# A change to a kernel

A Trainium2 kernel in Tile for eight cores. Each change is traced through the code before it is run; then its result is given, and at the end why.

## The inputs

From the reference program:

~~~python
D_MODEL = 1024
BATCH = 1
SEQ = 512
DEPTH = 1
MLA_HEADS = 8
MLA_Q_LORA = 256
MLA_KV_LORA = 256
MLA_NOPE = 64
MLA_ROPE = 32
MLA_V = 64
ROPE_THETA = 10000.0
DIL_PAIRS = ((128, 1), (512, 4), (2048, 16))
DIL_GROUPS = 3
DIL_HEADS_PER_GROUP = 4
DIL_HEAD_DIM = 128
DIL_HEADS = DIL_GROUPS * DIL_HEADS_PER_GROUP
MEM_LEN = 256
MEM_HEADS = 4
MEM_HEAD_DIM = 128
D_FF = 2816
N_BRANCHES = 3
Q_BLOCK = 128
EPS = 1e-5
ALPHA = (2 * DEPTH) ** 0.25
BETA = (8 * DEPTH) ** -0.25
MLA_OUT = MLA_HEADS * MLA_V
DIL_OUT = DIL_HEADS_PER_GROUP * DIL_HEAD_DIM
DIL_QKV = 3 * DIL_HEADS * DIL_HEAD_DIM
MEM_OUT = MEM_HEADS * MEM_HEAD_DIM
GATE_COLS = N_BRANCHES * D_MODEL
IN_SPLITS = (MLA_Q_LORA, MLA_KV_LORA, MLA_ROPE, DIL_QKV, MEM_OUT, GATE_COLS)
IN_COLS = MLA_Q_LORA + MLA_KV_LORA + MLA_ROPE + DIL_QKV + MEM_OUT + GATE_COLS
kernel_name = "hybrid_gated_mla_dilated_mem_encoder"
_first_inputs = setup_float32
_narrow_inputs = setup_float32
~~~

The reference program's inputs, by name, type and shape, before any split over the cores:

~~~text
x: bfloat16 [1, 512, 1024]
mem: bfloat16 [1, 256, 1024]
w_in: bfloat16 [1, 1024, 8736]
mla_q_norm: bfloat16 [1, 256]
mla_kv_norm: bfloat16 [1, 256]
w_uq: bfloat16 [1, 256, 768]
w_ukv: bfloat16 [1, 256, 1024]
w_mem_kv: bfloat16 [1, 1024, 1024]
w_br_mla: bfloat16 [1, 512, 1024]
w_br_dil: bfloat16 [1, 512, 1024]
w_br_mem: bfloat16 [1, 512, 1024]
w_o: bfloat16 [1, 1024, 1024]
ffn1_w_gate: bfloat16 [1, 1024, 2816]
ffn1_w_up: bfloat16 [1, 1024, 2816]
ffn1_w_down: bfloat16 [1, 2816, 1024]
ffn2_w_gate: bfloat16 [1, 1024, 2816]
ffn2_w_up: bfloat16 [1, 1024, 2816]
ffn2_w_down: bfloat16 [1, 2816, 1024]
ln1_g: bfloat16 [1, 1024]
ln1_b: bfloat16 [1, 1024]
ln2_g: bfloat16 [1, 1024]
ln2_b: bfloat16 [1, 1024]
ln3_g: bfloat16 [1, 1024]
ln3_b: bfloat16 [1, 1024]
~~~

## The kernel

This version passes the check below. Parts that the changes do not touch are left out, as marked.

~~~python
import contextlib
import numpy as np
import ml_dtypes
import concourse.bass as bass
from concourse import mybir
BF = mybir.dt.bfloat16
F32, FR = mybir.dt.float32, mybir.dt.float32r
I32 = mybir.dt.int32
AF = mybir.ActivationFunctionType
OP = mybir.AluOpType
AX = mybir.AxisListType
GROUPS = [list(range(8))]
ALPHA = 2.0 ** 0.25
EPS = 1e-5
CORE = ("core_a", "core_b", "hbm")
def input_shard_spec():
    return {
        "ffn1_w_gate": (None, None, CORE),
        "ffn1_w_up": (None, None, CORE),
        "ffn1_w_down": (None, CORE, None),
        "ffn2_w_gate": (None, None, CORE),
        "ffn2_w_up": (None, None, CORE),
        "ffn2_w_down": (None, CORE, None),
        "w_uq": (None, None, CORE),
        "w_ukv": (None, None, CORE),
    }
def _rope():
    pos = np.arange(512, dtype=np.float32)
    inv = (1.0 / (10000.0 ** (np.arange(0, 32, 2, dtype=np.float32) / 32))).astype(np.float32)
    ang = pos[:, None] * inv[None, :]
    cos, sin = np.cos(ang).T, np.sin(ang).T
    return np.concatenate([cos, cos, -sin, sin], 0).astype(np.float32)
# ... lines 33 to 35 left out
    scale = np.float32(96.0 ** -0.5)
# ... lines 37 to 55 left out
    sl = (2.0 ** (-8.0 * np.arange(1, 13, dtype=np.float32) / 12)).reshape(3, 4)
# ... lines 57 to 61 left out
def kernel(tc, ins, outs):
    nc = tc.nc
    V, S, G, PE, SP = nc.vector, nc.scalar, nc.gpsimd, nc.tensor, nc.sync
# ... lines 65 to 75 left out
    SYNC = mybir.DependencyInfo(mybir.DependencyClass.Sync, mybir.DependencyReason.DATA)
    with contextlib.ExitStack() as es:
        W = es.enter_context(tc.sbuf_pool(name="wts", bufs=1))
        A = es.enter_context(tc.sbuf_pool(name="acts", bufs=1))
        T = es.enter_context(tc.sbuf_pool(name="tmp", bufs=2))
        P = es.enter_context(tc.psum_pool(name="ps", bufs=1))
        es.enter_context(tc.manual_schedule())
        def mmp(shape=(128, 512), dt=F32, name="mm"):
            return P.tile(list(shape), dt, name=name, tag="mm", bufs=4)
        def accp(shape=(128, 512), dt=F32, name="acc"):
            return P.tile(list(shape), dt, name=name, tag="acc", bufs=2)
        def tpp(shape=(128, 1024), dt=BF, name="tp"):
            return P.tile(list(shape), dt, name=name, tag="tp", bufs=1)
        def stp(shape=(128, 512), dt=F32, name="st"):
            return P.tile(list(shape), dt, name=name, tag="st", bufs=1)
        def mm(o, lhsT, rhs, start, stop, **k):
            return PE.matmul(o, lhsT=lhsT, rhs=rhs, start=start, stop=stop, **k)
        def evac(eng, o, i, scale=None):
            if eng == "V":
                if scale is None:
                    return V.tensor_copy(o, i)
                return V.tensor_scalar(out=o, in0=i, scalar1=scale, scalar2=None, op0=OP.mult)
            if scale is None:
                return S.copy(o, i)
            return S.activation(o, i, AF.Copy, scale=scale)
        wsrc = W.tile([128, 512], BF, name="wsrc")
        V.memset(wsrc[:], 1.0)
        epst = W.tile([128, 1], F32, name="epst")
        V.memset(epst[:], EPS)
        def preload(func):
            d = T.tile([128, 1], F32, name="preload")
            S.activation(d[:], epst[:], func)
        def warm(n, cols=512):
            ps = mmp(name="warm")
            for i in range(n):
                mm(ps[:, :cols], wsrc[:, 0:128], wsrc[:, :cols], True, True)
        hold = []
        def load(o, i, **k):
            d = SP.dma_start(out=o, in_=i, **k)
            while hold:
                tc.add_manual_dep(d.ins, hold.pop().ins.name, SYNC)
            return d
        kp = "(k p) f -> p k f"
        x_nat = W.tile([128, 4, 1024], BF, name="x_nat", tag="xw")
        xv = ins["x"][0].rearrange("(t p) d -> p t d", p=128)
        wg1 = W.tile([128, 8, 352], BF, name="wg1", tag="wg")
        wu1 = W.tile([128, 8, 352], BF, name="wu1", tag="wu")
        cst = W.tile([128, 3, 128], BF, name="cst")
        ident, ones_d, ones_c = (cst[:, i, :] for i in range(3))
# ... lines 125 to 138 left out
        def load_down(i):
            wd = W.tile([128, 3, 1024], BF, name=f"wd{i}", tag="wd")
            src = ins[f"ffn{i}_w_down"][0]
            load(wd[:, 0:2, :], src[0:256, :].rearrange("(m p) d -> p m d", p=128))
            load(wd[0:96, 2, :], src[256:352, :])
            return wd
        wd1 = load_down(1)
        load(cst[:, 1:3, :], consts_d[:, 1:3, :])
        xo_nat = A.tile([64, 1024], BF, name="xo_nat")
        load(xo_nat[:], ins["x"][0].rearrange("(j r) d -> r j d", r=8)[bass.ds(pid, 1), :, :])
        eyea = W.tile([128, 128], F32, name="eyea")
        load(eyea[:], eyea_d[:])
        lnt = W.tile([128, 6, 8], BF, name="lnt")
        ln_nat = W.tile([48, 128], BF, name="ln_nat")
        win = ins["w_in"][0].rearrange("(k p) c -> p k c", k=8)
        wdil = W.tile([128, 8, 9, 128], BF, name="wdil", tag="dw")
        dilv = win[:, :, 544:5152].rearrange("p k (g h c) -> p k g h c", g=9, h=4)
        def load_dil(*gs):
            for g in gs:
                load(wdil[:, :, g, :], dilv[:, :, g, bass.ds(head, 1), :])
# ... lines 159 to 162 left out
        rs_in = [A.tile([128, 8, 8, 32], BF, name=f"rsin{h}") for h in range(2)]
        rs_out = [A.tile([128, 8, 8, 32], BF, name=f"rsout{h}") for h in range(2)]
        h1own = A.tile([128, 2, 8, 32], BF, name="h1own")
        h1all = A.tile([128, 2, 8, 8, 32], BF, name="h1all")
        CH = ((0, 32), (32, 64))
        h2own = [A.tile([128, 8, b - a], BF, name=f"h2own{a}") for a, b in CH]
# ... lines 169 to 171 left out
        c_own = A.tile([128, 5, 64], BF, name="c_own")
        c_all = A.tile([128, 8, 5, 64], BF, name="c_all")
        g_in = [A.tile([128, 8, 3, 32], BF, name=f"g_in{c}") for c in range(2)]
        g_all = [A.tile([128, 8, 3, 32], BF, name=f"g_all{c}") for c in range(2)]
        x_in = [A.tile([128, 8, 3, 32], BF, name=f"x_in{c}") for c in range(2)]
        x_all = [A.tile([128, 8, 3, 32], BF, name=f"x_all{c}") for c in range(2)]
        f_in = [A.tile([128, 256], BF, name=f"f_in{a}") for a, b in CH]
# ... lines 179 to 181 left out
        sems = list(cc.sems)
        def xchg(o, i, acquire=None, **kw):
            sem = sems.pop(0)
            inc = cc.remote_dma_broadcast_einops(o, i, remote_sem=sem, **kw)
            cc.wait_inc(sem, inc, acquire=[o if acquire is None else acquire])
        xT = W.tile([128, 8, 2, 8, 32], BF, name="xT", tag="xtw")
        def transpose_x(t, hs=(0, 1)):
            for h in hs:
                tp = P.tile([128, 4, 16, 8], BF, name="tpx", tag=("acc", "tp", "st", "acc")[2 * (t % 2) + h], bufs=(2, 1, 1, 2)[2 * (t % 2) + h])
                for d in range(4):
                    PE.transpose(tp[:, d], x_nat[:, t, 128 * (4 * h + d):128 * (4 * h + d) + 128], ident)
                evac("VS"[(h + t) % 2], xT[:, 4 * h:4 * h + 4, t // 2, :, 16 * (t % 2):16 * (t % 2) + 16].rearrange("p d r j -> p d j r"), tp[:])
        class Ffn:
            def __init__(f, n, rhs, wg, wu, wd, rin, rout):
                f.n, f.rhs, f.w, f.wd, f.rin, f.rout = n, rhs, (wg, wu), wd, rin, rout
                f.hT = T.tile([128, 3, 8 * n], BF, name="hT")
                f.vv = []
            def gates(f):
# ... lines 200 to 205 left out
                for m in range(3):
                    k = 128 if m < 2 else 96
                    th = T.tile([128, 8 * f.n], F32, name="th")
                    S.activation(th[:k], f.ps[m][:k, 0, :], AF.Tanh, scale=0.5)
                    vv = T.tile([128, 8 * f.n], F32, name="vv", bufs=3)
                    V.scalar_tensor_tensor(out=vv[:k], in0=th[:k], scalar=1.0, in1=f.ps[m][:k, 0, :], op0=OP.add, op1=OP.mult)
                    f.vv.append(vv)
            def up(f, m, act=True):
                k = 128 if m < 2 else 96
                ps = f.ps[m]
                for dt in range(8):
                    mm(ps[:k, 1, :], f.w[1][:, dt, 128 * m:128 * m + k], f.rhs(dt), dt == 0, dt == 7)
                if act:
                    f.act(m)
            def up_all(f):
                for d0 in (0, 4):
                    for m in range(3):
                        k = 128 if m < 2 else 96
                        for dt in range(d0, d0 + 4):
                            mm(f.ps[m][:k, 1, :], f.w[1][:, dt, 128 * m:128 * m + k], f.rhs(dt), dt == 0, dt == 7)
                for m in range(3):
                    f.act(m)
            def act(f, m):
                k = 128 if m < 2 else 96
                V.tensor_tensor(out=f.hT[:k, m, :], in0=f.vv[m][:k], in1=f.ps[m][:k, 1, :], op=OP.mult)
            def down(f, engs, mids={}):
                def part(ps, c, o, ms):
                    for m in ms:
                        k = 128 if m < 2 else 96
                        mm(ps[:, o, :, :], f.wd[:k, m, 128 * c:128 * c + 128], f.hT[:k, m, :], m == 0, m == 2)
# ... lines 236 to 251 left out
                return last
        def rs_start(res, nd=8, pool=None):
            acc = (pool or accp)((128, nd, 32))
            mm(acc[:], eyea[:], res, True, False)
            return acc
        def rs_sum(acc, rout, start=False):
            for r in range(8):
                mm(acc[:], ident, rout[:, r], start and r == 0, r == 7)
        def rs_tree(rout, res):
            t4 = T.tile([128, 4, 8, 32], F32, name="t4", tag="sb", bufs=1)
            y = T.tile([128, 8, 32], F32, name="yt", bufs=1)
            def half(eng, d):
                for o, a, b in ((t4[:, :, d], rout[:, 0:4, d], rout[:, 4:8, d]), (t4[:, 0:2, d], t4[:, 0:2, d], t4[:, 2:4, d]), (t4[:, 0, d], t4[:, 0, d], t4[:, 1, d])):
                    eng.tensor_tensor(out=o, in0=a, in1=b, op=OP.add)
            def last():
                V.scalar_tensor_tensor(out=y[:], in0=res, scalar=ALPHA, in1=t4[:, 0], op0=OP.mult, op1=OP.add)
            return y, half, last
        class Ln:
            def __init__(f, idx, pieces=1):
                f.idx, f.n, f.np = idx, 32, 0
                f.t1 = T.tile([128, 8, 32], F32, name="ln_t1")
                f.ysq = T.tile([128, 8, 32], BF, name="ysq")
                f.ybf = T.tile([128, 8, 32], BF, name="ybf")
                f.nd = 8 // pieces
            def add(f, y, psum=True, eng=V):
                sl = slice(f.nd * f.np, f.nd * f.np + f.nd)
                f.np += 1
                f.y = y
                if psum:
                    V.tensor_copy(f.t1[:, sl], y)
                    f.y, y = f.t1[:], f.t1[:, sl]
                S.activation(f.ysq[:, sl], y, AF.Square)
                eng.tensor_copy(f.ybf[:, sl], y)
            def stats(f):
                f.st = stp((128, 2, f.n))
                for k, src in enumerate((f.ybf, f.ysq)):
                    for dt in range(8):
                        mm(f.st[:, k, :], ones_d, src[:, dt, :], dt == 0, dt == 7)
            def finish(f, outv):
                f.part1()
                f.part2()
                f.scale()
                return f.shift(outv)
            def part1(f, pool=False):
                n = f.n
                var = T.tile([128, n], F32, name="var")
                musq = T.tile([128, n], F32, name="musq")
                f.rstd = T.tile([128, n], F32, name="rstd")
                parts = ((V, slice(0, 4)), (G, slice(4, 8))) if pool else ((V, slice(0, 8)),)
                S.activation(musq[:], f.st[:, 0, :], AF.Square)
                for i, (_, sl) in enumerate(parts):
                    V.tensor_tensor(out=f.t1[:, sl], in0=f.y[:, sl], in1=f.bc(f.st[:, 0, :])[:, sl], op=OP.subtract)
                    if i == 0:
                        V.scalar_tensor_tensor(out=var[:], in0=f.st[:, 1, :], scalar=EPS, in1=musq[:], op0=OP.add, op1=OP.subtract)
                S.activation(f.rstd[:], var[:], AF.Sqrt)
                for eng, sl in parts:
                    eng.tensor_tensor(out=f.t1[:, sl], in0=f.t1[:, sl], in1=f.gb(0)[:, sl], op=OP.mult)
            def part2(f):
                V.reciprocal(f.rstd[:], f.rstd[:])
            def bc(f, a):
                return a.unsqueeze(1).to_broadcast([128, 8, f.n])
            def gb(f, k):
                return lnt[:, 2 * f.idx + k, :].unsqueeze(2).to_broadcast([128, 8, f.n])
            def scale(f, sl=slice(0, 8), eng=V):
                eng.tensor_tensor(out=f.t1[:, sl], in0=f.t1[:, sl], in1=f.bc(f.rstd[:])[:, sl], op=OP.mult)
            def shift(f, outv, sl=slice(0, 8), eng=V):
                return eng.tensor_tensor(out=outv, in0=f.t1[:, sl], in1=f.gb(1)[:, sl], op=OP.add)
            def copy32(f, out32):
                G.tensor_tensor(out=out32, in0=f.t1[:], in1=f.gb(1), op=OP.add)
        class LnTok:
            def __init__(f):
                f.ysq = T.tile([128, 8, 32], BF, name="ysq")
                f.ybf = T.tile([128, 8, 32], BF, name="ybf")
                f.tp = tpp((128, 2, 128))
                f.st = stp((128, 2, 32))
                f.stt = T.tile([128, 2, 32], F32, name="stt")
            def add(f, y, d0, nd):
                sl = slice(d0, d0 + nd)
                V.tensor_copy(f.ybf[:, sl], y)
                S.activation(f.ysq[:, sl], f.ybf[:, sl], AF.Square)
            def stats(f):
                for k, src in enumerate((f.ybf, f.ysq)):
                    if k:
                        for dt in range(8):
                            q, e = dt // 2, dt % 2
                            PE.transpose(f.tp[32 * q:32 * q + 32, e, :], f.ybf[:, dt, :], ident)
                    for dt in range(8):
                        mm(f.st[:, k, :], ones_d, src[:, dt, :], dt == 0, dt == 7)
            def part1(f):
                nv = T.tile([128, 1], F32, name="nvar")
                f.rstd = T.tile([128, 1], F32, name="rstd1")
                f.t1 = T.tile([128, 256], F32, name="ln_t1")
                V.transpose(out=f.stt[:].rearrange("p k t -> p (k t)"), in_=f.st[:].rearrange("p k t -> p (k t)"))
                m = f.stt[:, 0, 0:1]
                V.scalar_tensor_tensor(out=nv[:], in0=m, scalar=m, in1=f.stt[:, 1, 0:1], op0=OP.mult, op1=OP.subtract)
                S.activation(f.rstd[:], nv[:], AF.Sqrt, bias=epst[:], scale=-1.0)
                V.scalar_tensor_tensor(out=f.t1[:], in0=f.tp[:].rearrange("p a b -> p (a b)"), scalar=m, in1=gbt[:, 0, :], op0=OP.subtract, op1=OP.mult)
                V.reciprocal(f.rstd[:], f.rstd[:])
            def store(f, c, q0, nq):
                ps = slice(32 * q0, 32 * (q0 + nq))
                V.scalar_tensor_tensor(out=f_in[c][ps], in0=f.t1[ps], scalar=f.rstd[ps, 0:1], in1=gbt[ps, 1, :], op0=OP.mult, op1=OP.add)
                f.send(c, q0, nq)
            def send(f, c, q0, nq):
                ps = slice(32 * q0, 32 * (q0 + nq))
                xchg(f_all[c][ps], f_in[c][ps], repeat="R t f -> S t R f")
                SP.dma_start(out=ov[c, q0:q0 + nq], in_=f_all[c][ps])
        ov = out[0].rearrange("(h j r) (q d) -> h q j r d", h=2, r=8, q=4)
        gbt = W.tile([128, 2, 256], BF, name="gbt")
        h1f = A.tile([128, 8, 64], F32, name="h1f")
        h2f = [A.tile([128, 8, b - a], F32, name=f"h2f{a}") for a, b in CH]
        xoT = A.tile([128, 8, 64], F32, name="xoT")
# ... lines 363 to 371 left out
        rsA = fA.down("VSVVS")
        tp = tpp((128, 8, 64))
        for dt in range(8):
            PE.transpose(tp[:, dt, :], xo_nat[:, 128 * dt:128 * dt + 128], ident[0:64, 0:64])
        V.tensor_copy(xoT[:], tp[:])
        fB = Ffn(32, lambda dt: xT[:, dt, 1], wg1, wu1, wd1, [rs_in[1][:]], [rs_out[1][:]])
        fB.gates()
        preload(AF.Sqrt)
        accA = accp((128, 8, 32))
        rs_sum(accA, rs_out[0][:], True)
        yA = T.tile([128, 8, 32], F32, name="yt", bufs=1)
        V.scalar_tensor_tensor(out=yA[:], in0=xoT[:, :, 0:32], scalar=ALPHA, in1=accA[:], op0=OP.mult, op1=OP.add)
        lnA = Ln(0)
        lnA.add(yA[:], psum=False)
        tp = tpp((128, 48))
        PE.transpose(tp[:], ln_nat[:], ident[0:48, 0:48])
        V.tensor_copy(lnt[:].rearrange("p a k -> p (a k)"), tp[:])
        fB.up(0)
        lnA.stats()
        lnA.part1()
        fB.up(1)
        lnA.part2()
        lnA.scale()
        fB.up(2)
        h1A = lnA.shift(h1own[:, 0])
# ... lines 397 to 399 left out
        accB = rs_start(xoT[:, :, 32:64])
        hold.append(rsA)
        wmq = W.tile([128, 8, 128], BF, name="wmq")
        load_dil(1, 2)
        load(wmq[:], win[:, :, 5152:5664].rearrange("p k (h c) -> p k h c", h=4)[:, :, bass.ds(head, 1), :])
        load_dil(4, 5)
        hold.append(h1A)
        mem_nat = A.tile([128, 2, 1024], BF, name="mem_nat")
        load(mem_nat[:], ins["mem"][0].rearrange("(m p) d -> p m d", p=128))
        hold.append(rsB)
        wc = W.tile([128, 8, 576], BF, name="wc", tag="cw")
        load(wc[:, 0:4, 0:544], win[:, 0:4, 0:544])
        load(wc[:, 4:8, 0:544], win[:, 4:8, 0:544])
        cng = W.tile([128, 4], BF, name="cng")
        load(cng[:, 0:2], ins["mla_q_norm"][0].rearrange("(k p) -> p k", p=128), allow_slow_non_contiguous=True)
        load(cng[:, 2:4], ins["mla_kv_norm"][0].rearrange("(k p) -> p k", p=128), allow_slow_non_contiguous=True)
        kcs = W.tile([128, 64], F32, name="kcs")
        load(kcs[64:128, :], kown_d[bass.ds(pid, 1), :, :])
        lm = W.tile([128, 64], F32, name="lm")
        load(lm[64:128, :], lmat_d[64:128, :])
        wgt = W.tile([128, 8, 384], BF, name="wgt")
        load(wgt[:], win[:, :, 5664:8736].rearrange("p k (r c) -> p k r c", r=8)[:, :, bass.ds(pid, 1), :])
        h1sel = A.tile([128, 2, 8, 2, 2, 32], BF, name="h1sel", tag="hs")
        qT = A.tile([128, 4, 2, 2, 64], BF, name="qT")
        kT = A.tile([128, 2, 2, 2, 2, 32], BF, name="kT")
        kv0T = A.tile([128, 2, 2, 256], BF, name="kv0T")
        v0 = A.tile([128, 4, 128], BF, name="v0")
        v12 = A.tile([128, 2, 2, 128], BF, name="v12")
        def select(hf):
            hv = h1all[:, hf].rearrange("p (u s b) d j -> p u s b d j", u=2, s=2)
            for u in range(2):
                V.tensor_copy(h1sel[:, :, :, hf, u, :], hv[:, u, bass.ds(half_v, 1), :, :, :].rearrange("p s b d j -> p (s b) d j"))
        def proj_kv0(hf, eng):
            pk = mmp((128, 2, 256))
            for k in range(2):
                for dt in range(8):
                    mm(pk[:, k, :], wdil[:, dt, 3 + 3 * k, :], h1all[:, hf, :, dt, :], dt == 0, dt == 7)
            evac(eng, kv0T[:, :, hf, :], pk[:])
        def proj_q(hf, pq, q):
            for dt in range(8):
                mm(pq[:, q, :], wdil[:, dt, q, :] if q < 3 else wmq[:, dt, :], h1sel[:, :, dt, hf].rearrange("p b u j -> p b (u j)"), dt == 0, dt == 7)
        def evac_q(hf, pq, eng):
            evac(eng, qT[:, :, hf], pq[:].rearrange("p q (b f) -> p q b f", b=2), scale=128.0 ** -0.5)
        def proj_k(hf, eng):
            pk = mmp((128, 2, 128))
            for g in range(2):
                for dt in range(8):
                    mm(pk[:, g, :], wdil[:, dt, 4 + g, :], h1sel[:, :, dt, hf].rearrange("p b u j -> p b (u j)"), dt == 0, dt == 7)
            evac(eng, kT[:, :, :, hf].rearrange("p q b u j -> p q b (u j)"), pk[:].rearrange("p q (b f) -> p q b f", b=2))
        def gate_mm(pg, hf, b, d0):
            for dt in range(d0, d0 + 4):
                mm(pg[:], wgt[:, dt, 128 * b:128 * b + 128], h1all[:, hf, :, dt, :], dt == 0, dt == 7)
        def gate_act(pg, hf, b):
            return lambda: S.activation(g_in[hf][:, :, b, :], pg[:], AF.Tanh, scale=0.5)
        def proj_gate(hf, b):
            pg = mmp((128, 8, 32))
            gate_mm(pg, hf, b, 0)
            gate_mm(pg, hf, b, 4)
            return gate_act(pg, hf, b)
        def send_g(hf):
            f = lambda t: t[:].rearrange("p s b j -> p s (b j)")
            xchg(f(g_all[hf]), f(g_in[hf]), rearrange="R p S f -> S p R f", acquire=g_all[hf][:])
        select(0)
        proj_kv0(0, "S")
        pq = mmp((128, 4, 128))
        proj_q(0, pq, 0)
        rs_sum(accB, rs_out[1][:])
# ... lines 467 to 480 left out
        memT = A.tile([128, 8, 256], BF, name="memT")
        for mt in range(2):
            for h in range(2):
                tp = P.tile([128, 4, 128], BF, name="tpm", tag="mm", bufs=4)
                for d in range(4):
                    PE.transpose(tp[:, d, :], mem_nat[:, mt, 128 * (4 * h + d):128 * (4 * h + d) + 128], ident)
                evac("SV"[mt], memT[:, 4 * h:4 * h + 4, 128 * mt:128 * mt + 128], tp[:])
        pc = stp((128, 5, 64))
        for t in range(5):
            k = 128 if t < 4 else 64
            o = pc[:, t, :] if t < 4 else pc[64:128, t, :]
            for dt in range(8):
                mm(o, wc[:, dt, 128 * t:128 * t + k], h1own[:, :, dt, :], dt == 0, dt == 7)
        c32 = A.tile([128, 4, 64], F32, name="c32")
        csq = A.tile([128, 4, 64], BF, name="csq")
        S.activation(csq[:], pc[:, 0:4, :], AF.Square)
        kt = A.tile([128, 64], F32, name="kt")
        V.tensor_tensor(out=kt[64:128, :], in0=pc[64:128, 4, :], in1=kcs[64:128, :], op=OP.mult)
        V.tensor_tensor(out=c32[:], in0=pc[:, 0:4, :], in1=cng[:].unsqueeze(2).to_broadcast([128, 4, 64]), op=OP.mult)
        pg0 = mmp((128, 8, 32))
        gate_mm(pg0, 0, 0, 0)
        pst = mmp((128, 3, 64))
        for q in range(2):
            for t in range(2):
                mm(pst[:, q, :], ones_c, csq[:, 2 * q + t, :], t == 0, t == 1)
        mm(pst[64:128, 2, :], lm[64:128, :], kt[64:128, :], True, True)
        gate_mm(pg0, 0, 0, 4)
        ga = [gate_act(pg0, 0, 0)]
        crs = A.tile([128, 128], F32, name="crs")
        S.activation(crs[:].rearrange("p (q j) -> p q j", q=2), pst[:, 0:2, :], AF.Sqrt, bias=epst[:])
        S.copy(c_own[64:128, 4, :], pst[64:128, 2, :])
        V.reciprocal(crs[:], crs[:])
        for q in range(2):
            cd = V.tensor_tensor(out=c_own[:, 2 * q:2 * q + 2, :], in0=c32[:, 2 * q:2 * q + 2, :],
                                 in1=crs[:, 64 * q:64 * q + 64].unsqueeze(1).to_broadcast([128, 2, 64]), op=OP.mult)
        xchg(c_all[:], c_own[:], repeat="R p t j -> S p R t j")
        hold.append(h1B)
        wuq = W.tile([128, 2, 128], BF, name="wuq")
        load(wuq[:, :, 0:96], ins["w_uq"][0].rearrange("(k p) c -> p k c", p=128))
        wukv = W.tile([128, 2, 128], BF, name="wukv")
        load(wukv[:], ins["w_ukv"][0].rearrange("(k p) c -> p k c", p=128))
        tqs = W.tile([128, 512], F32, name="tqs")
        load(tqs[:], tq_d[:])
        load_dil(7)
        hold.append(cd)
        load_dil(8)
        slp = W.tile([128, 4], F32, name="slp")
        load(slp[:], slopes_d[bass.ds(pid, 1), :, :])
        dists = W.tile([128, 2, 768], BF, name="dists")
        load(dists[:], dist_d[bass.ds(half, 1), :, :, :])
        wmem = W.tile([128, 8, 2, 128], BF, name="wmem")
        memv = ins["w_mem_kv"][0].rearrange("(k p) (t h c) -> p k t h c", k=8, t=2, h=4)
        for t in range(2):
            load(wmem[:, :, t, :], memv[:, :, t, bass.ds(head, 1), :])
        wbd = [W.tile([128, 4, 1024], BF, name="wbdil", tag="xtw"), W.tile([128, 4, 1024], BF, name="wbmem", tag="cw")]
        load(wbd[0][:], ins["w_br_dil"][0].rearrange("(h p) c -> p h c", p=128))
        load(wbd[1][:], ins["w_br_mem"][0].rearrange("(h p) c -> p h c", p=128))
        wbm = W.tile([128, 4, 1024], BF, name="wbm", tag="xw")
        load(wbm[:], ins["w_br_mla"][0].rearrange("(h p) c -> p h c", p=128))
        wo = W.tile([128, 8, 1024], BF, name="wo", tag="dw")
        wov = ins["w_o"][0].rearrange("(k p) c -> p k c", p=128)
        ga += [proj_gate(0, 1), proj_gate(0, 2)]
        preload(AF.Tanh)
        for g in ga:
            g()
        send_g(0)
        select(1)
        proj_kv0(1, "S")
        G.tensor_copy(wuq[:, :, 96:112], wuq[:, :, 80:96])
        G.tensor_copy(wuq[:, :, 112:128], wuq[:, :, 64:80])
        qx = A.tile([128, 512], FR, name="qx")
        kx = A.tile([128, 512], FR, name="kx")
        vx = A.tile([128, 4, 2, 64], BF, name="vx")
        ps = mmp()
        for k in range(2):
            mm(ps[:], wuq[:, k, :], c_all[:, :, k, :], k == 0, k == 1)
        rj = lambda t, c: t[:].rearrange("p (r c j) -> p r c j", r=8, c=2)[:, :, c]
        for c in range(2):
            V.tensor_tensor(out=qx[:, 256 * c:256 * c + 256].rearrange("p (r j) -> p r j", r=8), in0=rj(ps, c), in1=rj(tqs, c), op=OP.mult)
        ps = mmp()
        for k in range(2):
            mm(ps[0:64, :], wukv[:, k, 0:64], c_all[:, :, 2 + k, :], k == 0, k == 1)
        S.copy(kx[0:64, :], ps[0:64, :])
        V.tensor_copy(kx[64:128, :].rearrange("p (r j) -> p r j", r=8), c_all[64:128, :, 4, :])
        ps = mmp((128, 4, 64))
        for t in range(4):
            for e in range(2):
# ... lines 568 to 571 left out
        kmT = A.tile([128, 256], BF, name="kmT")
        vm = A.tile([128, 2, 128], BF, name="vm")
        bias = A.tile([128, 2, 768], F32, name="bias")
        class Mla:
            def __init__(f, c, t):
                f.c, f.t = c, t
            def s1(f):
                f.ps = mmp()
                mm(f.ps[:], qx[:, 256 * f.c + 128 * f.t:256 * f.c + 128 * f.t + 128], kx[:], True, True)
            def s2(f):
                nm = T.tile([128, 1], F32, name="nm")
                V.tensor_reduce(out=nm[:], in_=f.ps[:], axis=AX.X, op=OP.max, negate=True)
                f.pr = T.tile([128, 512], BF, name="pr", bufs=3)
                f.den = T.tile([128, 1], F32, name="den", bufs=3)
                S.activation(f.pr[:], f.ps[:], AF.Exp, bias=nm[:], accum_out=f.den[:])
            def s4(f):
                rd = T.tile([128, 1], F32, name="rd")
                V.reciprocal(rd[:], f.den[:])
                V.tensor_scalar(out=f.pr[:], in0=f.pr[:], scalar1=rd[:], scalar2=None, op0=OP.mult)
            def s5(f, eng="S"):
                tp = tpx((128, 4, 128))
                for k in range(4):
                    PE.transpose(tp[:, k, :], f.pr[:, 128 * k:128 * k + 128], ident)
                f.pT = T.tile([128, 4, 128], BF, name="pT")
                evac(eng, f.pT[:], tp[:])
            def s7(f):
                po = accp((128, 128))
                for k in range(4):
                    mm(po[:], vx[:, k].rearrange("p e c -> p (e c)"), f.pT[:, k, :], k == 0, k == 3)
                f.last = S.activation(x_in[f.c][:, 4 * f.t:4 * f.t + 4, 2, :], po[:].rearrange("p (r j) -> p r j", r=4), AF.Copy, scale=slp[:, 3:4])
        class Dil:
            def __init__(f, c):
                f.c = c
            def s1(f):
                c = f.c
                f.ps0, f.ps1 = mmp(), mmp()
                q = lambda g: qT[:, g, c].rearrange("p b f -> p (b f)")
                mm(f.ps0[:], q(0), kv0T[:, 0].rearrange("p h f -> p (h f)"), True, True)
                for g in range(2):
                    for b in range(2):
                        mm(f.ps1[64 * b:64 * b + 64, 128 * g:128 * g + 128], qT[:, 1 + g, c, b], kT[:, g, b].rearrange("p h u j -> p (h u j)"), True, True)
                mm(f.ps1[:, 256:512], q(3), kmT[:], True, True)
            def s2(f):
                c = f.c
                sb = T.tile([128, 768], F32, name="sb", bufs=1)
                mx = T.tile([128, 4], F32, name="mx")
                nx = T.tile([128, 2], F32, name="nx")
                V.tensor_tensor_reduce(out=sb[:, 0:512], in0=f.ps0[:], in1=bias[:, c, 0:512], scale=1.0, scalar=-3.0e38, op0=OP.add, op1=OP.max, accum_out=mx[:, 0:1])
                V.tensor_tensor_reduce(out=sb[:, 512:768], in0=f.ps1[:, 0:256], in1=bias[:, c, 512:768], scale=1.0, scalar=mx[:, 0:1], op0=OP.add, op1=OP.max, accum_out=mx[:, 1:2])
                V.tensor_reduce(out=nx[:, 1:2], in_=f.ps1[:, 256:512], axis=AX.X, op=OP.max, negate=True)
                V.tensor_scalar(out=nx[:, 0:1], in0=mx[:, 1:2], scalar1=-1.0, scalar2=None, op0=OP.mult)
                f.pr = T.tile([128, 1024], BF, name="prd")
                f.den = T.tile([128, 2], F32, name="dend")
                S.activation(f.pr[:, 0:768], sb[:], AF.Exp, bias=nx[:, 0:1], accum_out=f.den[:, 0:1])
                S.activation(f.pr[:, 768:1024], f.ps1[:, 256:512], AF.Exp, bias=nx[:, 1:2], accum_out=f.den[:, 1:2])
            def s4(f):
                rd = T.tile([128, 2], F32, name="rdd")
                V.reciprocal(rd[:], f.den[:])
                V.tensor_scalar(out=f.pr[:, 0:768], in0=f.pr[:, 0:768], scalar1=rd[:, 0:1], scalar2=None, op0=OP.mult)
                V.tensor_scalar(out=f.pr[:, 768:1024], in0=f.pr[:, 768:1024], scalar1=rd[:, 1:2], scalar2=None, op0=OP.mult)
            def s5(f):
                tp = tpx((128, 8, 128))
                for k in range(8):
                    PE.transpose(tp[:, k, :], f.pr[:, 128 * k:128 * k + 128], ident)
                f.pT = T.tile([128, 8, 128], BF, name="pTd")
                evac("V", f.pT[:], tp[:])
            def s7(f):
                po = accp((128, 2, 2, 2, 32))
                dil = po[:, 0].rearrange("p b u j -> p b (u j)")
                for k in range(4):
                    mm(po[:, 0], v0[:, k, :], f.pT[:, k, :], k == 0, False)
                for b in range(2):
                    for k in range(2):
                        mm(dil[:, b], v12[:, b, k, :], f.pT[:, 4 + k, 64 * b:64 * b + 64], False, b == 1 and k == 1)
                for k in range(2):
                    mm(po[:, 1], vm[:, k, :], f.pT[:, 6 + k, :], k == 0, k == 1)
                xv = x_in[f.c][:].rearrange("p (u s b) x j -> p u s b x j", u=2, s=2)
                for x in range(2):
                    f.last = evac("V", xv[:, :, bass.ds(half_v, 1), :, x, :].rearrange("p u s b j -> p (u s) b j"), po[:, x].rearrange("p b u j -> p u b j"), scale=0.5)
        def send_x(c):
            f = lambda t: t[:].rearrange("p s x j -> p s (x j)")
            xchg(f(x_all[c]), f(x_in[c]), rearrange="R p S f -> S p R f", acquire=x_all[c][:])
        def fill_gate(b):
            proj_gate(1, b)()
            if b == 2:
                send_g(1)
        def fill_q():
            pq = mmp((128, 4, 128))
            for q in range(4):
                proj_q(1, pq, q)
            evac_q(1, pq, "V")
        def fill_k():
            proj_k(1, "V")
            tp = mmp((128, 4, 128), BF)
            for k in range(4):
                PE.transpose(tp[:, k, :], kv0T[:, 1, k // 2, 128 * (k % 2):128 * (k % 2) + 128], ident)
            evac("V", v0[:], tp[:])
        def fill_v12():
            for b in range(2):
                pv = mmp((128, 2, 128))
                for dt in range(8):
                    mm(pv[:].rearrange("p g c -> p (g c)"), h1sel[:, b, dt].rearrange("p h u j -> p (h u j)"), wdil[:, dt, 7:9, :], dt == 0, dt == 7)
                evac("V", v12[:, b], pv[:])
        def fill_bias():
            for g, (lo, hi) in enumerate(((0, 512), (512, 640), (640, 768))):
                S.activation(bias[:, :, lo:hi], dists[:, :, lo:hi], AF.Copy, scale=slp[:, g:g + 1])
        def fill_mem_kv():
            ps = mmp()
            for dt in range(8):
                mm(ps[:, 0:256], wmem[:, dt, 0, :], memT[:, dt, :], dt == 0, dt == 7)
            for mt in range(2):
                for dt in range(8):
                    mm(ps[:, 256 + 128 * mt:384 + 128 * mt], memT[:, dt, 128 * mt:128 * mt + 128], wmem[:, dt, 1, :], dt == 0, dt == 7)
            evac("V", kmT[:], ps[:, 0:256])
            evac("S", vm[:], ps[:, 256:512].rearrange("p (m c) -> p m c", m=2))
        tpi = [0]
        def tpx(shape):
            tpi[0] += 1
            return P.tile(list(shape), BF, name="tpa", tag=("tp", "st")[tpi[0] % 2], bufs=1)
        fill_bias()
        for c in range(2):
            G.memset(x_in[c][:], 0.0)
        gy = [A.tile([128, 2, 8, 32], F32, name=f"gy{c}", tag=("hs", f"gy{c}")[c]) for c in range(2)]
        mrg = [A.tile([128, 8, 32], BF, name=f"mrg{c}") for c in range(2)]
        asel = [A.tile([128, 4, 2, 32], BF, name=f"asel{c}") for c in range(2)]
        msel = [A.tile([128, 4, 32], BF, name=f"msel{c}") for c in range(2)]
        def pick(c):
            G.tensor_copy(asel[c][:], x_all[c][:].rearrange("p (h s) x j -> p h s x j", s=2)[:, :, bass.ds(srcs_g, 1), 0:2, :].rearrange("p h s x j -> p h (s x) j"))
            mv = x_all[c][:, :, 2, :].rearrange("p (h e) j -> p h e j", e=2)
            G.tensor_tensor(out=msel[c][:], in0=mv[:, :, 0, :], in1=mv[:, :, 1, :], op=OP.add)
        def branch(w, src, pool):
            ps = pool((128, 8, 32))
            for c in range(8):
                for h in range(4):
                    mm(ps[:, c, :], w[:, h, 128 * c:128 * c + 128], src[:, h], h == 0, h == 3)
            return ps
        def branches(c, pools):
            return [branch(w, src, p) for w, src, p in zip((wbd[0], wbd[1], wbm), (asel[c][:, :, 0], asel[c][:, :, 1], msel[c]), pools)]
        def gating(c, ps):
            gv = g_all[c][:].rearrange("p r k j -> p (r k) j").rearrange("p (b d) j -> p b d j", b=3)
            y = gy[c]
            gated = lambda o, b, p: V.scalar_tensor_tensor(out=o, in0=gv[:, b], scalar=1.0, in1=p[:], op0=OP.add, op1=OP.mult)
            gated(y[:, 0], 1, ps[0])
            yield
            gated(y[:, 1], 2, ps[1])
            yield
            V.tensor_tensor(out=y[:, 0], in0=y[:, 0], in1=y[:, 1], op=OP.add)
            gated(y[:, 1], 0, ps[2])
            V.tensor_tensor(out=mrg[c][:], in0=y[:, 0], in1=y[:, 1], op=OP.add)
            yield
        def w_out(c, acc, d0, n):
            for dt in range(n):
                for ct in range(8):
                    mm(acc[:, dt, :], wo[:, ct, 128 * (d0 + dt):128 * (d0 + dt) + 128], mrg[c][:, ct], False, dt == n - 1 and ct == 7)
        MA0, MA1, DA, MB0, DB, MB1 = Mla(0, 0), Mla(0, 1), Dil(0), Mla(1, 0), Dil(1), Mla(1, 1)
        def start(it):
            it.s1()
            it.s2()
        fill_k()
        start(MA0)
        fill_v12()
        start(MA1)
        MA0.s4()
        MA1.s4()
        fill_mem_kv()
        MA0.s5()
        MA1.s5()
        start(DA)
        fill_q()
        DA.s4()
        MA0.s7()
        MA1.s7()
        fill_gate(0)
        DA.s5()
        start(MB0)
        DA.s7()
        send_x(0)
        pick(0)
        DB.s1()
        MB0.s4()
        DB.s2()
        start(MB1)
        MB0.s5("V")
        fill_gate(1)
        bA = branches(0, (mmp, accp, mmp))
        gA = gating(0, bA)
        next(gA)
        DB.s4()
        MB1.s4()
        MB0.s7()
        next(gA)
        DB.s5()
        next(gA)
        fill_gate(2)
        MB1.s5()
        DB.s7()
        acc2 = [rs_start(h1f[:, 4 * h:4 * h + 4, 0:32], 4, mmp) for h in range(2)]
        MB1.s7()
        load(wo[:, 0:2, :], wov[:, 0:2, :])
        hold.append(DA.last)
        load(wo[:, 2:4, :], wov[:, 2:4, :])
        load(wo[:, 4:8, :], wov[:, 4:8, :])
        wg2 = W.tile([128, 8, 352], BF, name="wg2", tag="wg")
        wu2 = W.tile([128, 8, 352], BF, name="wu2", tag="wu")
        load(wg2[:], ins["ffn2_w_gate"][0].rearrange(kp, k=8))
        send_x(1)
        pick(1)
        hold.append(MB1.last)
        load(wu2[:], ins["ffn2_w_up"][0].rearrange(kp, k=8))
        preload(AF.Sqrt)
        l2 = [Ln(1, 2), Ln(1)]
        for h in range(2):
            w_out(0, acc2[h], 4 * h, 4)
            l2[0].add(acc2[h][:])
        warm(1)
        l2[0].stats()
        acc21 = rs_start(h1f[:, :, 32:64])
        bB = branches(1, (mmp, mmp, accp))
        l2[0].part1(True)
        l2[0].part2()
        for h in range(2):
            sl = slice(4 * h, 4 * h + 4)
            l2[0].scale(sl)
            h2A = l2[0].shift(h2own[0][:, sl], sl)
            xchg(h2all[:, 0, :, sl], h2own[0][:, sl], repeat="R p d j -> S p R d j")
        hold.append(h2A)
        wd2 = load_down(2)
        for k, nm in enumerate(("ln3_g", "ln3_b")):
            for q in range(4):
                load(gbt[32 * q:32 * q + 32, k, :], ins[nm][0][256 * q:256 * q + 256].unsqueeze(0).to_broadcast([32, 256]))
        l2[0].copy32(h2f[0][:])
        preload(AF.Tanh)
        for _ in gating(1, bB):
            pass
        F = [Ffn(32, lambda dt, c=c: h2all[:, c, :, dt, :], wg2, wu2, wd2,
                 [rs_in[0][:]] if c == 0 else split(rs_in[1]), [rs_out[0][:]] if c == 0 else split(rs_out[1])) for c in range(2)]
        o30 = A.tile([128, 8, 32], BF, name="o30")
        F[0].gates()
# ... lines 810 to 817 left out
        l2[1].part2()
        l2[1].scale()
        F[0].up(2)
        l2[1].shift(h2own[1][:])
# ... lines 822 to 825 left out
        preload(AF.Sqrt)
        y, half, last = rs_tree(rs_out[0][:], h2f[0][:])
        half(G, slice(4, 8))
        half(V, slice(0, 4))
        F[1].up(0)
        F[1].up(1)
        last()
        n0 = Ln(2)
        n0.add(y[:], psum=False, eng=G)
        F[1].up(2)
        F[1].down("SVSSS", {-1: lambda: (n0.stats(), n0.part1()), 0: n0.part2, 1: lambda: (n0.scale(), n0.shift(o30[:]))})
        accs = [rs_start(h2f[1][:, 4 * h:4 * h + 4], 4) for h in range(2)]
        n1 = LnTok()
        tp = mmp((128, 2, 128), BF)
        for dt in range(8):
            PE.transpose(tp[32 * (dt // 2):32 * (dt // 2) + 32, dt % 2, :], o30[:, dt, :], ident)
        V.tensor_copy(f_in[0][:], tp[:].rearrange("p a b -> p (a b)"))
        n1.send(0, 0, 4)
        for h in range(2):
# ... lines 845 to 851 left out
~~~

## The check

Each version is built for the chip and then run in the instruction-level simulator with its race detector on. The run must end, and the outputs must be finite and agree with the reference within bounds. A version can fail by a data race, a semaphore race, a deadlock, NaN or inf, wrong values, a read of memory that it has not written, or a refusal by the build. The simulator fills memory that was never written with NaN and refuses most reads of bytes that still belong to an earlier tile. Tile gives a tile its slot at its first write; tiles of one tag take their slots in the order in which the code first writes them, while other ready work may be reordered; a deadlock over slots is found when the kernel is built.

## Change 1, to the kernel above

~~~diff
--- before.py
+++ after.py
@@ -536,7 +536,8 @@
         load(wbd[0][:], ins["w_br_dil"][0].rearrange("(h p) c -> p h c", p=128))
         load(wbd[1][:], ins["w_br_mem"][0].rearrange("(h p) c -> p h c", p=128))
         wbm = W.tile([128, 4, 1024], BF, name="wbm", tag="xw")
-        load(wbm[:], ins["w_br_mla"][0].rearrange("(h p) c -> p h c", p=128))
+        wbmv = ins["w_br_mla"][0].rearrange("(h p) c -> p h c", p=128)
+        load(wbm[:, 0:2, :], wbmv[:, 0:2, :])
         wo = W.tile([128, 8, 1024], BF, name="wo", tag="dw")
         wov = ins["w_o"][0].rearrange("(k p) c -> p k c", p=128)
         ga += [proj_gate(0, 1), proj_gate(0, 2)]
@@ -610,31 +611,40 @@
                 for g in range(2):
                     for b in range(2):
                         mm(f.ps1[64 * b:64 * b + 64, 128 * g:128 * g + 128], qT[:, 1 + g, c, b], kT[:, g, b].rearrange("p h u j -> p (h u j)"), True, True)
-                mm(f.ps1[:, 256:512], q(3), kmT[:], True, True)
+            def s1m(f):
+                mm(f.ps1[:, 256:512], qT[:, 3, f.c].rearrange("p b f -> p (b f)"), kmT[:], True, True)
             def s2(f):
                 c = f.c
                 sb = T.tile([128, 768], F32, name="sb", bufs=1)
                 mx = T.tile([128, 4], F32, name="mx")
-                nx = T.tile([128, 2], F32, name="nx")
+                nx = T.tile([128, 1], F32, name="nx")
                 V.tensor_tensor_reduce(out=sb[:, 0:512], in0=f.ps0[:], in1=bias[:, c, 0:512], scale=1.0, scalar=-3.0e38, op0=OP.add, op1=OP.max, accum_out=mx[:, 0:1])
                 V.tensor_tensor_reduce(out=sb[:, 512:768], in0=f.ps1[:, 0:256], in1=bias[:, c, 512:768], scale=1.0, scalar=mx[:, 0:1], op0=OP.add, op1=OP.max, accum_out=mx[:, 1:2])
-                V.tensor_reduce(out=nx[:, 1:2], in_=f.ps1[:, 256:512], axis=AX.X, op=OP.max, negate=True)
-                V.tensor_scalar(out=nx[:, 0:1], in0=mx[:, 1:2], scalar1=-1.0, scalar2=None, op0=OP.mult)
+                V.tensor_scalar(out=nx[:], in0=mx[:, 1:2], scalar1=-1.0, scalar2=None, op0=OP.mult)
                 f.pr = T.tile([128, 1024], BF, name="prd")
                 f.den = T.tile([128, 2], F32, name="dend")
-                S.activation(f.pr[:, 0:768], sb[:], AF.Exp, bias=nx[:, 0:1], accum_out=f.den[:, 0:1])
-                S.activation(f.pr[:, 768:1024], f.ps1[:, 256:512], AF.Exp, bias=nx[:, 1:2], accum_out=f.den[:, 1:2])
-            def s4(f):
-                rd = T.tile([128, 2], F32, name="rdd")
-                V.reciprocal(rd[:], f.den[:])
-                V.tensor_scalar(out=f.pr[:, 0:768], in0=f.pr[:, 0:768], scalar1=rd[:, 0:1], scalar2=None, op0=OP.mult)
-                V.tensor_scalar(out=f.pr[:, 768:1024], in0=f.pr[:, 768:1024], scalar1=rd[:, 1:2], scalar2=None, op0=OP.mult)
+                S.activation(f.pr[:, 0:768], sb[:], AF.Exp, bias=nx[:], accum_out=f.den[:, 0:1])
+            def s2m(f):
+                nxm = T.tile([128, 1], F32, name="nxm")
+                V.tensor_reduce(out=nxm[:], in_=f.ps1[:, 256:512], axis=AX.X, op=OP.max, negate=True)
+                S.activation(f.pr[:, 768:1024], f.ps1[:, 256:512], AF.Exp, bias=nxm[:], accum_out=f.den[:, 1:2])
+            def s4(f, i=0):
+                sl = (slice(0, 768), slice(768, 1024))[i]
+                rd = T.tile([128, 1], F32, name="rdd")
+                V.reciprocal(rd[:], f.den[:, i:i + 1])
+                V.tensor_scalar(out=f.pr[:, sl], in0=f.pr[:, sl], scalar1=rd[:], scalar2=None, op0=OP.mult)
             def s5(f):
-                tp = tpx((128, 8, 128))
-                for k in range(8):
+                tp = tpx((128, 6, 128))
+                for k in range(6):
                     PE.transpose(tp[:, k, :], f.pr[:, 128 * k:128 * k + 128], ident)
-                f.pT = T.tile([128, 8, 128], BF, name="pTd")
+                f.pT = T.tile([128, 6, 128], BF, name="pTd")
                 evac("V", f.pT[:], tp[:])
+            def s5m(f):
+                tp = tpx((128, 2, 128))
+                for k in range(2):
+                    PE.transpose(tp[:, k, :], f.pr[:, 768 + 128 * k:896 + 128 * k], ident)
+                f.pTm = T.tile([128, 2, 128], BF, name="pTm")
+                evac("S", f.pTm[:], tp[:])
             def s7(f):
                 po = accp((128, 2, 2, 2, 32))
                 dil = po[:, 0].rearrange("p b u j -> p b (u j)")
@@ -644,7 +654,7 @@
                     for k in range(2):
                         mm(dil[:, b], v12[:, b, k, :], f.pT[:, 4 + k, 64 * b:64 * b + 64], False, b == 1 and k == 1)
                 for k in range(2):
-                    mm(po[:, 1], vm[:, k, :], f.pT[:, 6 + k, :], k == 0, k == 1)
+                    mm(po[:, 1], vm[:, k, :], f.pTm[:, k, :], k == 0, k == 1)
                 xv = x_in[f.c][:].rearrange("p (u s b) x j -> p u s b x j", u=2, s=2)
                 for x in range(2):
                     f.last = evac("V", xv[:, :, bass.ds(half_v, 1), :, x, :].rearrange("p u s b j -> p (u s) b j"), po[:, x].rearrange("p b u j -> p u b j"), scale=0.5)
@@ -668,13 +678,16 @@
             evac("V", v0[:], tp[:])
         def fill_v12():
             for b in range(2):
-                pv = mmp((128, 2, 128))
+                pv = accp((128, 2, 128))
                 for dt in range(8):
                     mm(pv[:].rearrange("p g c -> p (g c)"), h1sel[:, b, dt].rearrange("p h u j -> p (h u j)"), wdil[:, dt, 7:9, :], dt == 0, dt == 7)
                 evac("V", v12[:, b], pv[:])
-        def fill_bias():
+        def fill_bias(c, eng):
             for g, (lo, hi) in enumerate(((0, 512), (512, 640), (640, 768))):
-                S.activation(bias[:, :, lo:hi], dists[:, :, lo:hi], AF.Copy, scale=slp[:, g:g + 1])
+                if eng is S:
+                    S.activation(bias[:, c, lo:hi], dists[:, c, lo:hi], AF.Copy, scale=slp[:, g:g + 1])
+                else:
+                    eng.tensor_scalar(out=bias[:, c, lo:hi], in0=dists[:, c, lo:hi], scalar1=slp[:, g:g + 1], scalar2=None, op0=OP.mult)
         def fill_mem_kv():
             ps = mmp()
             for dt in range(8):
@@ -688,9 +701,10 @@
         def tpx(shape):
             tpi[0] += 1
             return P.tile(list(shape), BF, name="tpa", tag=("tp", "st")[tpi[0] % 2], bufs=1)
-        fill_bias()
+        fill_bias(0, S)
         for c in range(2):
             G.memset(x_in[c][:], 0.0)
+        fill_bias(1, G)
         gy = [A.tile([128, 2, 8, 32], F32, name=f"gy{c}", tag=("hs", f"gy{c}")[c]) for c in range(2)]
         mrg = [A.tile([128, 8, 32], BF, name=f"mrg{c}") for c in range(2)]
         asel = [A.tile([128, 4, 2, 32], BF, name=f"asel{c}") for c in range(2)]
@@ -729,48 +743,58 @@
             it.s2()
         fill_k()
         start(MA0)
+        start(MA1)
+        DA.s1()
         fill_v12()
-        start(MA1)
+        DA.s2()
         MA0.s4()
         MA1.s4()
         fill_mem_kv()
         MA0.s5()
         MA1.s5()
-        start(DA)
+        DA.s1m()
+        DA.s4()
+        DA.s5()
+        DA.s2m()
         fill_q()
-        DA.s4()
         MA0.s7()
         MA1.s7()
+        DA.s4(1)
+        MB0.s1()
+        DA.s5m()
         fill_gate(0)
-        DA.s5()
-        start(MB0)
         DA.s7()
         send_x(0)
         pick(0)
+        hold.append(DA.last)
+        load(wbm[:, 2:4, :], wbmv[:, 2:4, :])
+        for h in range(2):
+            load(wo[:, :, 512 * h:512 * h + 512], wov[:, :, 512 * h:512 * h + 512])
+        MB0.s2()
         DB.s1()
+        DB.s1m()
+        DB.s2()
+        fill_gate(1)
         MB0.s4()
-        DB.s2()
         start(MB1)
         MB0.s5("V")
-        fill_gate(1)
+        fill_gate(2)
+        DB.s2m()
+        DB.s4()
+        DB.s4(1)
+        DB.s5()
+        DB.s5m()
+        MB0.s7()
+        MB1.s4()
         bA = branches(0, (mmp, accp, mmp))
         gA = gating(0, bA)
         next(gA)
-        DB.s4()
-        MB1.s4()
-        MB0.s7()
         next(gA)
-        DB.s5()
-        next(gA)
-        fill_gate(2)
         MB1.s5()
         DB.s7()
         acc2 = [rs_start(h1f[:, 4 * h:4 * h + 4, 0:32], 4, mmp) for h in range(2)]
         MB1.s7()
-        load(wo[:, 0:2, :], wov[:, 0:2, :])
-        hold.append(DA.last)
-        load(wo[:, 2:4, :], wov[:, 2:4, :])
-        load(wo[:, 4:8, :], wov[:, 4:8, :])
+        next(gA)
         wg2 = W.tile([128, 8, 352], BF, name="wg2", tag="wg")
         wu2 = W.tile([128, 8, 352], BF, name="wu2", tag="wu")
         load(wg2[:], ins["ffn2_w_gate"][0].rearrange(kp, k=8))
~~~

### Trace

1. The diff, hunk by hunk.
   - `wbm` (tag "xw") is loaded as `wbm[:, 0:2, :]`; the other half moves later through `wbmv`.
   - `Dil` is split. `s1m` writes `ps1[:, 256:512]`, `s2m` does the memory softmax, `s4(i)` normalises one part, and `s5`/`s5m` transpose 6 and 2 blocks into `pTd`/`pTm`. `nx` narrows and `nxm` is new.
   - `s7` reads `f.pTm`.
   - `fill_v12` takes tag "acc" instead of "mm".
   - `fill_bias(c, eng)` fills one half of `bias`: `c=0` on S, `c=1` on G after the `x_in` memsets.
   - The schedule is reordered, the `wo` loads become two column halves after `DA.last`, and the third `next(gA)` moves after `MB1.s7()`.

2. Coverage of split buffers. Which bytes of `wbm` and `wo` are written before `branch` and `w_out` read them? `wbm` gets rows 0:2, then 2:4, so all of `h` 0..3, and both loads stand above `branches(0, ...)`. `wo` gets columns 0:512 and 512:1024 with all 8 `k`, so all 1024 columns are written. Both views keep three dimensions, with the partition first. `wbmv` is defined in the same function above its later use.

3. Tile reuse behind those loads. `wo` shares "dw" with `wdil`. The readers of `wdil` are the `proj_kv0` calls, `proj_q`, `proj_k` and `fill_v12`; the last printed ones, in `fill_q`, stand before the new `wo` loads. `fill_gate` reads `wgt`. The slot wait thus points only backward. `gy[0]` shares "hs" with `h1sel`, whose last readers are in `fill_v12` and `fill_q`; the first `next(gA)` comes after both.

4. Does the `hold` on SP close a cycle? `hold.append(DA.last)` is popped by `load(wbm[:, 2:4, :], ...)`. `DA.last` is the V evacuation in `DA.s7`, whose inputs are `pT`, `pTm`, `v0`, `v12` and `vm`; it writes `x_in[0]`. None comes from a load written later. `cd` was already popped by `load_dil(8)`, so no stale entry exists. The later `MB1.last` entry goes to the `wu2` load as before.

5. PSUM tag "mm", four banks. First writes run: `fill_k` two, MA0, MA1, DA `ps0`, DA `ps1`, mem_kv, fill_q, MB0, gate0, DB `ps0`, DB `ps1`, gate1, MB1, gate2, bA0, bA2, acc2a, acc2b.
   - At DA `ps0`/`ps1`, the two `fill_k` banks have been evacuated by V above.
   - At mem_kv, MA0's bank was freed by its Exp on S. fill_q can take MA1's bank.
   - At gate0, even in strict rotation the needed bank is DA `ps1`, whose last reader `DA.s2m()` stands above it.
   - At gate2, rotation needs DB `ps0`, released in `DB.s2()`. bA0 needs DB `ps1`, released in `DB.s2m()`.
   - acc2b needs gate2's bank, freed by its Tanh. With bA2 still live until the third `next(gA)`, three tiles are live.
   No request waits on a reader written after it.

6. Tags "acc", "tp" and "st". "acc" gives pv, pv, MA0, MA1, DA, MB0, bA1, DB, MB1. The DB tile in rotation needs MB0's bank, freed by the activation in `MB0.s7`; the MB1 tile needs bA1's, freed by the second `next(gA)`. `tpx` alternates st, tp, st: MA0, MA1, DA.s5, DA.s5m, MB0, DB.s5, DB.s5m, MB1. Each takes the bank of the tile two before, evacuated above: DA.s5 needs MA0's S copy, DB.s5m needs MB0's V copy, MB1 needs DB.s5's V copy. Six blocks are 6·128·2 = 1536 bytes, within a 2048-byte bank.

7. The split bank `ps1`. Does the late `start=True` in `DA.s1m` destroy or collide with columns 0:256? The Trainium skill's page on PSUM says that `first_mm` clears the written bits of the bank and not its data, so finished columns survive. It also warns that a TensorE write and a VectorE read of one bank and quadrant together raise an error. In DA, `s2` reads columns 0:256 before `s1m` is written, so the tile dependency on the bank orders the write after the read. In DB, `s1m` comes before `s2` and the read waits on the matmuls. `kmT` is written in `fill_mem_kv()`, above both `s1m` calls.

8. Softmax pieces, DA. `s2` writes `pr[:, 0:768]` and `den[:, 0:1]`; `s4()` takes the reciprocal of column 0 only. `s2m` writes `pr[:, 768:1024]` and `den[:, 1:2]`; `s4(1)` follows, then `s5m`, then `s7`. The `s5m` slices are 768:896 and 896:1024. DB runs s2, s2m, s4, s4(1), s5, s5m, s7. The branches were normalised separately before, so the values agree. `f.pTm` exists before both `s7` calls.

9. SBUF rotation. `pr` has 3 slots: MB1 takes MA0's, last read in `MA0.s5`. `pT` has 2: MB0 takes MA0's, last read in `MA0.s7()`, above `MB0.s5`. `prd`, `dend`, `pTd` and `pTm` have two each, for DA and DB. `sb` has one: DB waits for DA's Exp. In bytes, `pTd` loses 2·512 and `pTm` adds 2·512; only `nxm` grows the total, by tens of bytes.

10. `fill_bias(1, G)`. Operands are `dists` (bf16), the fp32 `slp[:, g:g+1]` and the fp32 `bias`, all SBUF; GpSimd cannot touch PSUM and is not asked to. The three ranges cover 0:768 for each `c`. DA reads `bias[:, 0]` from S, DB reads `bias[:, 1]` from G. On G this work precedes `pick(0)`, so `DB.s2` does not wait for the exchange. The Trainium skill does not spell out a GpSimd `tensor_scalar` with a pointer scalar.

11. Inputs of the advanced calls. `DA.s1` needs `kT` (finished in `fill_k`), `kv0T` and `qT[:, :, 0]`, whose `evac_q(0, ...)` is not among the printed lines; `fill_q` writes half 1 only, and DA stood before it already. `DB.s1` stays after `fill_q`. `x_in[0]` gets MA0, MA1 and DA before `send_x(0)`. `x_in[1]` gets MB0, DB and MB1 before `send_x(1)`. `g_in[1]` gets gates 0, 1, 2 before `send_g(1)`.

12. Semaphores. `xchg` pops in trace order: send_x(0), send_g(1), send_x(1), identical to the old order and on every core. `mrg[0]` is finished by the third `next(gA)`, before `w_out(0, ...)`.

13. Weighing. No fault was met. The riskiest new access is `DA.s1m` writing a bank whose other half is in use; it closes because `DA.s2()` stands before `DA.s1m()` and the bank is tracked as one tile. The remaining doubt is the GpSimd scalar form and the unprinted lines. The forecast is a pass.

Verdict before the run: it passes the check (chance of passing: 88 in 100).

### Result

The version passed the check.

## Why change 1 passed

A near version read memory that it had not written, or went out of bounds:

~~~text
concourse.bass_interp.WorkerFailure: Worker process crashed during simulation: 1 (exit code 1), 2 (exit code 1), 3 (exit code 1), 4 (exit code 1), 5 (exit code 1), 6 (exit code 1), 7 (exit code 1)
Worker 1 raised RuntimeError: Attempt to read data for sbuf tensor wbm_763 (id: 98) accessed memory that's potentially conflicting with
- x_nat_112 (line 119, id: 8)
(The other workers' errors are in this exception's `raised`, and on stderr.)
~~~

From that version to this one:

~~~diff
--- before.py
+++ after.py
@@ -767,4 +767,8 @@
         send_x(0)
         pick(0)
+        hold.append(DA.last)
+        load(wbm[:, 2:4, :], wbmv[:, 2:4, :])
+        for h in range(2):
+            load(wo[:, :, 512 * h:512 * h + 512], wov[:, :, 512 * h:512 * h + 512])
         MB0.s2()
         DB.s1()
@@ -792,8 +796,4 @@
         MB1.s7()
         next(gA)
-        hold.append(DA.last)
-        load(wbm[:, 2:4, :], wbmv[:, 2:4, :])
-        for h in range(2):
-            load(wo[:, :, 512 * h:512 * h + 512], wov[:, :, 512 * h:512 * h + 512])
         wg2 = W.tile([128, 8, 352], BF, name="wg2", tag="wg")
         wu2 = W.tile([128, 8, 352], BF, name="wu2", tag="wu")
~~~

The place most likely to break is `wbm`, whose load change 1 splits in two. `load(wbm[:, 0:2, :], wbmv[:, 0:2, :])` stays early; the tile has tag "xw" and takes the bytes of `x_nat`. The second half, `load(wbm[:, 2:4, :], wbmv[:, 2:4, :])`, must be written in the code before the first reader of those rows. That reader is `branch`, called by `bA = branches(0, (mmp, accp, mmp))`, where `wbm` is multiplied for h in 0..3. In the passing version the load stands after `pick(0)`, well above `bA`, so Tile records a read after a write and makes the matmul wait.

The near version has the same load, and both `wo` loads, after `MB1.s7()` and `next(gA)`, below `bA`. Dependencies follow the order in which the code writes accesses, so nothing made the matmuls wait for a load written later. The run stopped on a read of `wbm_763` in memory conflicting with `x_nat_112`: rows 2:4 still held the earlier tile's data. The `wo` loads were not at fault there, since `w_out(0, ...)` comes after both positions.

The deciding rules are Tile's dependency tracking in written order and the checker's refusal of an earlier tile's bytes, which the message shows.

The trace in hindsight. The forecast was right. Step 2 decided it: of the two `wbm` halves it says that both loads "stand above `branches(0, ...)`". That is exactly the order the near version broke, although step 13 ranked `DA.s1m` as the riskiest access instead. The bank lists of steps 5 and 6 recount correctly: 19 "mm" tiles, 9 "acc" tiles, 8 `tpx` tiles, and 1536 bytes for six blocks. Step 11 rested on the unprinted `evac_q(0, ...)`. Step 10 left open whether GpSimd accepts `tensor_scalar` with a pointer scalar; the result settles that the build and simulator accept it and that the values agree. On a chip this is not run.

To carry over. When a weight load is split and one part is moved later, check that every part is still written in the code above the first matmul that reads its rows, because a load written below that reader does not hold it back.
